# A change to a kernel

A Trainium2 kernel in Tile. Each change is traced through the code before it is run; then its result is given, and at the end why.

## The inputs

From the reference program:

~~~python
D_MODEL = 2048
BATCH = 1
SEQ = 256
DEPTH = 1
CHUNK = 64
Q_BLOCK = 128
EPS = 1e-6
MIX_WIDTH = D_MODEL
N_GROUPS = 4
GROUP_WIDTH = MIX_WIDTH // N_GROUPS
CONV_WIDTH = 3
POOL_WINDOWS = (2, 4, 8, 16)
POOL_GROUP_DIM = GROUP_WIDTH // len(POOL_WINDOWS)
GLA_HEADS = 4
GLA_VALUE_DIM = GROUP_WIDTH // GLA_HEADS
GLA_KEY_DIM = GLA_VALUE_DIM // 2
GLA_RANK = 16
GLA_TAU = 16.0
FOX_HEADS = 4
FOX_HEAD_DIM = GROUP_WIDTH // FOX_HEADS
FOX_GATE_BIAS = 3.0
D_FF = -(-8 * D_MODEL // (3 * 256)) * 256
IN_SPLITS = (
    GROUP_WIDTH, GROUP_WIDTH, GROUP_WIDTH,
    GROUP_WIDTH,
    GLA_HEADS * GLA_KEY_DIM, GLA_HEADS * GLA_KEY_DIM, GROUP_WIDTH, GROUP_WIDTH, GLA_RANK,
    GROUP_WIDTH, GROUP_WIDTH, GROUP_WIDTH, FOX_HEADS,
)
IN_COLS = sum(IN_SPLITS)
kernel_name = 'hybrid_conv_pool_gla_fox_trunk'
_first_inputs = setup_inputs
_narrow_inputs = setup_inputs
~~~

The reference program's inputs, by name, type and shape:

~~~text
x: float32 [1, 256, 2048]
norm_mix_g: float32 [1, 2048]
w_in: float32 [1, 2048, 5140]
conv_w: float32 [1, 3, 1, 512]
pool_w: float32 [1, 4, 128, 128]
pool_scale: float32 [1, 512]
gla_w_decay: float32 [1, 16, 256]
gla_b_decay: float32 [1, 256]
gla_out_g: float32 [1, 128]
fox_q_g: float32 [1, 128]
fox_k_g: float32 [1, 128]
fox_b_f: float32 [1, 4]
w_out: float32 [1, 2048, 2048]
norm_ffn_g: float32 [1, 2048]
w_gate: float32 [1, 2048, 5632]
w_up: float32 [1, 2048, 5632]
w_down: float32 [1, 5632, 2048]
~~~

## The kernel

This version passes the check below.

~~~python
from contextlib import ExitStack
import numpy as np
import concourse.bass as bass
import concourse.tile as tile
from concourse import mybir
from concourse._compat import with_exitstack
F32 = mybir.dt.float32
BF16 = mybir.dt.bfloat16
F32R = mybir.dt.float32r
U8 = mybir.dt.uint8
AF = mybir.ActivationFunctionType
ALU = mybir.AluOpType
AX = mybir.AxisListType
P = 128
T = 256
D = 2048
KT = D // P
FF = 5632
FT = FF // P
EPS = 1e-6
LOOK = 3
AHEAD = 200
WARM = 10
LEVELS = (32, 16, 8, 4, 2, 1)
CB, CC, CH, PU = 0, 512, 1024, 1536
GQ, GK, GV, GG, GA = 2048, 2304, 2560, 3072, 3584
FQ, FK, FV, FGATE = 3600, 4112, 4624, 5136
P_G1, P_G2, P_CONV, P_PSC, P_BDEC, P_OUTG, P_FQG, P_FKG, P_BF = 0, 16, 32, 44, 48, 50, 51, 52, 53
NPAR = 54
C_ID, C_ONE, C_CAUS, C_RST, C_CNT, NCON = 0, 128, 384, 640, 896, 960
def shape_constants():
    c = np.zeros((P, NCON), np.float32)
    i = np.arange(P)
    s, t = i[:, None], i[None, :]
    c[:, C_ID:C_ID + P] = s == t
    c[:, C_ONE:C_ONE + T] = 1.0
    c[:, C_CAUS + P:C_CAUS + T] = np.where(t <= s, 0.0, -1e30)
    c[:, C_RST:C_RST + T] = (np.arange(T) % 64) != 0
    for g in range(4):
        n = 2 << g
        c[:, C_CNT + 16 * g:C_CNT + 16 * (g + 1)] = np.float32(1.0) / np.minimum(np.arange(16) + 1, n).astype(np.float32)
    m = [(s // (2 * h) == t // (2 * h)) & (s // h != t // h) for h in LEVELS]
    m.append((s < 64) & (t >= 64))
    return c, np.stack(m, axis=1).astype(np.float32)
@with_exitstack
def trunk_kernel(ctx: ExitStack, tc: tile.TileContext, a, out):
    nc = tc.nc
    V, S, PE = nc.vector, nc.scalar, nc.tensor
    keep = ctx.enter_context(tc.tile_pool(name="keep", bufs=1))
    wpool = ctx.enter_context(tc.tile_pool(name="wpool", bufs=4))
    ev = ctx.enter_context(tc.tile_pool(name="ev", bufs=2))
    psA = ctx.enter_context(tc.tile_pool(name="psA", bufs=6, space=bass.MemoryType.PSUM))
    psM = ctx.enter_context(tc.tile_pool(name="psM", bufs=2, space=bass.MemoryType.PSUM))
    def acc():
        return psA.tile([P, 512], F32, name="acc")
    def misc():
        return psM.tile([P, 512], F32, name="misc")
    xT = keep.tile([P, KT, T], F32, name="xT")
    par = keep.tile([P, NPAR], F32, name="par")
    con = keep.tile([P, NCON], F32, name="con")
    u = keep.tile([P, KT, 2, T], F32R, name="u")
    rb = keep.tile([P, T], F32, name="rb")
    rcol = keep.tile([P, 2], F32, name="rcol")
    mixer = ExitStack()
    mx = mixer.enter_context(tc.tile_pool(name="mx", bufs=1))
    k4 = mixer.enter_context(tc.tile_pool(name="k4", bufs=7))
    k2 = mixer.enter_context(tc.tile_pool(name="k2", bufs=2))
    msk = mx.tile([P, 7, P], U8, name="msk")
    wdec = mx.tile([16, T], F32, name="wdec")
    poolw = mx.tile([P, 4, P], F32, name="poolw")
    y = mx.tile([P, KT, 2, T], F32R, name="y")
    wsm = y[:, 0:4].rearrange("p a b t -> p (a b t)").rearrange("p (k c) -> p k c", k=KT)
    wsm_raw = k2.tile([P, KT, 20], F32, name="wsm_raw", tag="ar", bufs=2)
    ident = con[:, C_ID:C_ID + P]
    ones = con[:, C_ONE:C_ONE + P]
    staged = {}
    issued = [0]
    total = a["wall"].shape[0]
    def stage_through(n, ahead=AHEAD, parts=1):
        while issued[0] <= min(n, total - 1):
            i = issued[0]
            raw = wpool.tile([P, 1024], F32, name="raw", bufs=3)
            hi = wpool.tile([P, 1024], F32R, name="hi")
            lo = wpool.tile([P, 1024], F32R, name="lo")
            with tc.high_priority(offset=ahead):
                for q in range(parts):
                    c = slice(q * 1024 // parts, (q + 1) * 1024 // parts)
                    nc.sync.dma_start(out=raw[:, c], in_=a["wall"][i][:, c])
                    S.copy(out=hi[:, c], in_=raw[:, c])
                    V.tensor_tensor(out=lo[:, c], in0=raw[:, c], in1=hi[:, c].bitcast(F32), op=ALU.subtract)
            staged[i] = (hi, lo)
            issued[0] += 1
    tasks = []
    used = [0]
    def side(n):
        while n > 0 and tasks:
            try:
                next(tasks[0])
                n -= 1
            except StopIteration:
                tasks.pop(0)
    def next_chunk():
        i = used[0]
        used[0] += 1
        stage_through(i + LOOK)
        return staged.pop(i)
    def block_fm(rhs, order, steps=0, tail=False):
        b = [acc(), acc()]
        n = len(order)
        for c0 in range(0, n, 4):
            hi, lo = next_chunk()
            hi = hi.rearrange("p (k c) -> p k c", k=4)
            lo = lo.rearrange("p (k c) -> p k c", k=4)
            for kk in range(4):
                k = order[c0 + kk]
                first, last = c0 + kk == 0, c0 + kk == n - 1
                if tail:
                    continue
                for m in range(2):
                    cs = slice(m * P, (m + 1) * P)
                    def whole():
                        PE.matmul(b[m], lhsT=hi[:, kk, cs], rhs=rhs[:, k], start=first, stop=last)
                    def rest():
                        PE.matmul(b[m][:, T:], lhsT=lo[:, kk, cs], rhs=rhs[:, k, 0], start=False, stop=False,
                                  skip_group_check=True)
                    for f in (whole, rest) if first else (rest, whole):
                        f()
            if tail:
                turns = [(kk, m) for kk in range(4) for m in range(2)]
                if c0 + 4 == n:
                    turns = [(kk, m) for m in range(2) for kk in range(4)]
                for kk, m in turns:
                    k = order[c0 + kk]
                    cs = slice(m * P, (m + 1) * P)
                    o = b[m][:, :T]
                    PE.matmul(o, lhsT=hi[:, kk, cs], rhs=rhs[:, k, 0], start=c0 + kk == 0, stop=False)
                    PE.matmul(o, lhsT=hi[:, kk, cs], rhs=rhs[:, k, 1], start=False, stop=False)
                    PE.matmul(o, lhsT=lo[:, kk, cs], rhs=rhs[:, k, 0], start=False, stop=c0 + kk == n - 1)
            side(steps)
        return b
    def block_lead():
        b = [acc(), acc()]
        for k0 in range(0, KT, 2):
            if k0 % 4 == 0:
                hi, lo = [v.rearrange("p (k c) -> p k c", k=4) for v in next_chunk()]
            def whole():
                for k in (k0, k0 + 1):
                    for m in range(2):
                        PE.matmul(b[m], lhsT=hi[:, k % 4, m * P:(m + 1) * P], rhs=u[:, k], start=k == 0,
                                  stop=k == KT - 1)
            def rest():
                for k in (k0, k0 + 1):
                    for m in range(2):
                        PE.matmul(b[m][:, T:], lhsT=lo[:, k % 4, m * P:(m + 1) * P], rhs=u[:, k, 0], start=False,
                                  stop=False, skip_group_check=True)
            end = k0 + 2 == KT
            for f in (rest, whole) if end else (whole, rest):
                f()
        return b
    def block_tm(steps=0):
        b = [acc(), acc()]
        for c0 in range(0, KT, 2):
            hi, lo = next_chunk()
            hi = hi.rearrange("p (k c) -> p k c", k=2)
            lo = lo.rearrange("p (k c) -> p k c", k=2)
            for kk in range(2):
                k = c0 + kk
                for t in range(2):
                    ts = slice(t * P, (t + 1) * P)
                    PE.matmul(b[t], lhsT=u[:, k, 0, ts], rhs=hi[:, kk], start=k == 0, stop=False)
                    PE.matmul(b[t], lhsT=u[:, k, 1, ts], rhs=hi[:, kk], start=False, stop=False)
                    PE.matmul(b[t], lhsT=u[:, k, 0, ts], rhs=lo[:, kk], start=False, stop=k == KT - 1)
            side(steps)
        return b
    def halves(bank):
        t1 = ev.tile([P, T], F32, name="t1")
        S.copy(out=t1, in_=bank[:, T:])
        t2 = ev.tile([P, T], F32, name="t2")
        V.tensor_tensor(out=t2, in0=bank[:, :T], in1=t1, op=ALU.add)
        return t2
    def split_into(dst, src):
        S.copy(out=dst[:, 0], in_=src)
        V.tensor_tensor(out=dst[:, 1], in0=src, in1=dst[:, 0].bitcast(F32), op=ALU.subtract)
    def split_scaled(dst, src, scale):
        S.activation(out=dst[:, 0], in_=src, func=AF.Copy, scale=scale)
        V.scalar_tensor_tensor(out=dst[:, 1], in0=src, scalar=scale, in1=dst[:, 0].bitcast(F32),
                               op0=ALU.mult, op1=ALU.subtract)
    def rsqrt_of(dst, src, pool, mul, n):
        v = pool.tile([P, n], F32, name=f"rs_v{n}")
        V.tensor_scalar(out=v, in0=src, scalar1=mul, scalar2=EPS, op0=ALU.mult, op1=ALU.add)
        r = pool.tile([P, n], F32, name=f"rs_r{n}")
        S.activation(out=r, in_=v, func=AF.Sqrt)
        V.reciprocal(out=r, in_=r)
        q = pool.tile([P, n], F32, name=f"rs_q{n}")
        V.tensor_tensor(out=q, in0=r, in1=r, op=ALU.mult)
        V.tensor_tensor(out=q, in0=q, in1=v, op=ALU.mult)
        V.tensor_scalar(out=q, in0=q, scalar1=-0.5, scalar2=1.5, op0=ALU.mult, op1=ALU.add)
        V.tensor_tensor(out=dst, in0=r, in1=q, op=ALU.mult)
    def token_rstd(sq):
        ps = misc()
        for t in range(2):
            PE.matmul(ps[:, t:t + 1], lhsT=sq[:, t * P:(t + 1) * P], rhs=con[:, C_ONE:C_ONE + 1], start=True, stop=True)
        rsqrt_of(rcol, ps[:, 0:2], ev, 1.0 / D, 2)
        yield
        yield
        ps2 = misc()
        for t in range(2):
            dg = ev.tile([P, P], F32, name="dg")
            V.tensor_scalar(out=dg, in0=ident, scalar1=rcol[:, t:t + 1], scalar2=None, op0=ALU.mult)
            PE.matmul(ps2[:, t * P:(t + 1) * P], lhsT=ones, rhs=dg, start=True, stop=True)
        S.copy(out=rb, in_=ps2[:, :T])
        yield
    first = tc.high_priority(offset=1000)
    first.__enter__()
    idle = k2.tile([P, 512], BF16, name="idle", tag="ee", bufs=1)
    V.memset(idle, 0.0)
    S.copy(out=rcol, in_=idle[:, 0:2])
    warm = misc()
    for i in range(WARM):
        PE.matmul(warm, lhsT=idle[:, 0:P], rhs=idle, start=True, stop=True)
    def split_u(k):
        g = par[:, P_G1 + k:P_G1 + k + 1]
        S.activation(out=u[:, k, 0], in_=xT[:, k], func=AF.Copy, scale=g)
        V.scalar_tensor_tensor(out=u[:, k, 1], in0=xT[:, k], scalar=g, in1=u[:, k, 0].bitcast(F32),
                               op0=ALU.mult, op1=ALU.subtract)
    nc.scalar.dma_start(out=par, in_=a["par"])
    V.memset(wsm.bitcast(F32), 0.0)
    for j in range(4):
        for h in (0, 2):
            ks = slice(4 * j + h, 4 * j + h + 2)
            nc.sync.dma_start(out=xT[:, ks], in_=a["xT"][:, ks])
            if h == 0:
                stage_through(j, 0, 2)
            split_u(4 * j + h)
            split_u(4 * j + h + 1)
    nc.sync.dma_start(out=wsm_raw, in_=a["wsm"])
    first.__exit__(None, None, None)
    nc.sync.dma_start(out=con, in_=a["con"])
    nc.sync.dma_start(out=wdec, in_=a["wdec"])
    msk_raw = k4.tile([P, 7, P], F32, name="msk_raw", tag="k4")
    nc.sync.dma_start(out=msk_raw, in_=a["msk"])
    nc.sync.dma_start(out=poolw, in_=a["poolw"])
    sq = mx.tile([P, T], F32, name="sq")
    bs = acc()
    def first_norm():
        for j in range(4):
            part = k4.tile([P, 4, T], F32, name="sqp", tag="k4")
            S.activation(out=part, in_=xT[:, 4 * j:4 * j + 4], func=AF.Square)
            if j == 0:
                total_sq = part
            else:
                V.tensor_tensor(out=total_sq, in0=total_sq, in1=part, op=ALU.add)
            yield
        half = total_sq[:, 0:2]
        V.tensor_tensor(out=half, in0=half, in1=total_sq[:, 2:4], op=ALU.add)
        V.tensor_tensor(out=sq, in0=half[:, 0], in1=half[:, 1], op=ALU.add)
    def split_small():
        for c, w, s0 in ((0, 16, 0), (32, 4, 16)):
            S.copy(out=wsm[:, :, c:c + w], in_=wsm_raw[:, :, s0:s0 + w])
            V.tensor_tensor(out=wsm[:, :, 64 + c:64 + c + w], in0=wsm_raw[:, :, s0:s0 + w],
                            in1=wsm[:, :, c:c + w].bitcast(F32), op=ALU.subtract)
    def log_sigmoid(m, e, part, shape):
        S.activation(out=e, in_=e, func=AF.Exp, scale=-1.0)
        yield
        z = k2.tile(shape, F32, name="lsz", tag="qe", bufs=2)[part]
        V.tensor_scalar(out=z, in0=e, scalar1=2.0, scalar2=None, op0=ALU.add)
        w = k2.tile(shape, F32, name="lsw", tag="ke", bufs=2)[part]
        V.reciprocal(out=w, in_=z)
        yield
        yield
        yield
        yield
        V.tensor_tensor(out=z, in0=e, in1=w, op=ALU.mult)
        V.tensor_tensor(out=w, in0=z, in1=z, op=ALU.mult)
        yield
        V.tensor_scalar(out=e, in0=w, scalar1=1.0 / 13, scalar2=None, op0=ALU.mult)
        for c in (11, 9, 7, 5, 3):
            V.scalar_tensor_tensor(out=e, in0=e, scalar=1.0 / c, in1=w, op0=ALU.add, op1=ALU.mult)
            yield
        V.scalar_tensor_tensor(out=e, in0=e, scalar=1.0, in1=z, op0=ALU.add, op1=ALU.mult)
        V.scalar_tensor_tensor(out=m, in0=e, scalar=-2.0, in1=m, op0=ALU.mult, op1=ALU.add)
        yield
    gqT = k2.tile([P, 2, T], F32, name="gqT", bufs=1)
    gkT = k2.tile([P, 2, T], F32, name="gkT", bufs=1)
    cum = k2.tile([P, 2, T], F32, name="cum", bufs=1)
    pt = [k2.tile([P, 4, P], F32, name=f"pt{i}", bufs=1) for i in range(3)]
    fcum = mx.tile([36, T], F32, name="fcum")
    fmin = mx.tile([36, T], F32, name="fmin")
    fe = mx.tile([36, T], F32, name="fe")
    fhl = [mx.tile([36, T], F32R, name=f"fhl{i}") for i in range(2)]
    sel = mx.tile([36, 512], F32R, name="sel")
    fcol = mx.tile([P, 2, 4], F32, name="fcol")
    fsel = slice(32, 36)
    def gates():
        t1 = k2.tile([36, 512], F32, name="sm1", tag="qe", bufs=2)
        S.copy(out=t1, in_=bs[64:100])
        t2 = k2.tile([36, 512], F32, name="sm2", tag="ke", bufs=2)
        V.tensor_tensor(out=t2, in0=bs[0:36], in1=t1, op=ALU.add)
        z = k2.tile([36, T], F32, name="smz", tag="qe", bufs=2)
        V.tensor_tensor(out=z, in0=t2[:, :T], in1=t2[:, T:], op=ALU.add)
        V.tensor_tensor(out=z, in0=z, in1=rb[0:36], op=ALU.mult)
        yield
        fs = slice(32, 36)
        bf = par[fs, P_BF:P_BF + 1]
        V.tensor_scalar(out=fmin[fs], in0=z[fs], scalar1=bf, scalar2=0.0, op0=ALU.add, op1=ALU.min)
        S.activation(out=fe[fs], in_=z[fs], func=AF.Abs, bias=bf)
        ps = misc()
        for f in range(2):
            PE.matmul(ps[:, f * T:(f + 1) * T], lhsT=wdec[:, f * P:(f + 1) * P], rhs=z[0:16], start=True, stop=True)
        m = k2.tile([P, 2, T], F32, name="gm", tag="ar", bufs=2)
        e = k2.tile([P, 2, T], F32, name="ge", tag="ee", bufs=1)
        for f in range(2):
            bd = par[:, P_BDEC + f:P_BDEC + f + 1]
            pf = ps[:, f * T:(f + 1) * T]
            V.tensor_scalar(out=m[:, f], in0=pf, scalar1=bd, scalar2=0.0, op0=ALU.add, op1=ALU.min)
            S.activation(out=e[:, f], in_=pf, func=AF.Abs, bias=bd)
        yield
        yield from log_sigmoid(m, e, slice(0, P), [P, 2, T])
        for f in range(2):
            V.tensor_tensor_scan(out=cum[:, f], data0=con[:, C_RST:C_RST + T], data1=m[:, f], initial=0.0,
                                 op0=ALU.mult, op1=ALU.add)
        yield
    def forget():
        fs = slice(32, 36)
        yield from log_sigmoid(fmin[fs], fe[fs], fs, [36, T])
        V.tensor_tensor_scan(out=fcum[fs], data0=con[fs, C_ONE:C_ONE + T], data1=fmin[fs], initial=0.0,
                             op0=ALU.mult, op1=ALU.add)
        V.tensor_scalar(out=sel[fs].rearrange("p (h q) -> p h q", h=4),
                        in0=ident[fs, 32:36, None].broadcast_to([4, 4, P]), scalar1=-1.0, scalar2=None, op0=ALU.mult)
        V.tensor_copy(out=fhl[0][fs], in_=fcum[fs])
        V.tensor_tensor(out=fhl[1][fs], in0=fcum[fs], in1=fhl[0][fs].bitcast(F32), op=ALU.subtract)
        yield
        yield
        ps = misc()
        for t in range(2):
            PE.transpose(out=ps[:, t * 4:t * 4 + 4], in_=fcum[fs, t * P:(t + 1) * P], identity=ident[fs, 32:36])
        V.tensor_copy(out=fcol.rearrange("p t h -> p (t h)"), in_=ps[:, 0:8])
        yield
    def scores(qe, ke, pairs):
        banks = [misc(), misc()]
        for n, (st, tt) in enumerate(pairs):
            for h in range(4):
                b = slice(64 * (h % 2), 64 * (h % 2) + 64)
                c = 2 * n + h // 2
                PE.matmul(banks[h % 2][:, c * P:(c + 1) * P], lhsT=ke[b, h // 2, st * P:(st + 1) * P],
                          rhs=qe[b, h // 2, tt * P:(tt + 1) * P], start=True, stop=True)
        return [x[:, :2 * len(pairs) * P].rearrange("p (c t) -> p c t", t=P) for x in banks]
    def gla():
        V.tensor_copy(out=msk, in_=msk_raw)
        a64 = None
        args = [(gqT, gkT)]
        for li in range(9):
            if li < 8:
                ar = k2.tile([P, 2, T], F32, name="ar", bufs=2)
                if li < 6:
                    h = LEVELS[li]
                    cv = cum.rearrange("p f (n two h) -> p (f n) two h", two=2, h=h)
                    av = ar.rearrange("p f (n two h) -> p (f n) two h", two=2, h=h)
                    ref = cv[:, :, 0, h - 1:h].broadcast_to([P, T // h, h])
                    V.tensor_tensor(out=av[:, :, 0], in0=ref, in1=cv[:, :, 0], op=ALU.subtract)
                    V.tensor_tensor(out=av[:, :, 1], in0=cv[:, :, 1], in1=ref, op=ALU.subtract)
                else:
                    cv = cum.rearrange("p f (c t) -> p f c t", c=4)
                    av = ar.rearrange("p f (c t) -> p f c t", c=4)
                    def last(c):
                        return cv[:, :, c, 63:64].broadcast_to([P, 2, 64])
                    if li == 6:
                        for c in (0, 2):
                            V.tensor_tensor(out=av[:, :, c], in0=last(c), in1=cv[:, :, c], op=ALU.subtract)
                            V.tensor_copy(out=av[:, :, c + 1], in_=cv[:, :, c + 1])
                        a64 = av
                    else:
                        V.tensor_tensor(out=av[:, :, 0], in0=a64[:, :, 0], in1=last(1), op=ALU.add)
                        V.tensor_tensor(out=av[:, :, 1], in0=last(1), in1=cv[:, :, 1], op=ALU.subtract)
                        V.tensor_copy(out=av[:, :, 2], in_=cv[:, :, 2])
                        V.tensor_tensor(out=av[:, :, 3], in0=cv[:, :, 3], in1=last(2), op=ALU.add)
                yield
                ee = k2.tile([P, 2, T], F32, name="ee", bufs=1)
                S.activation(out=ee, in_=ar, func=AF.Exp, scale=1.0 / 16)
                qe = k2.tile([P, 2, T], F32, name="qe", bufs=2)
                V.tensor_tensor(out=qe, in0=gqT, in1=ee, op=ALU.mult)
                yield
                ke = k2.tile([P, 2, T], F32, name="ke", bufs=2)
                V.tensor_tensor(out=ke, in0=gkT, in1=ee, op=ALU.mult)
                args.append((qe, ke))
                yield
            if li == 1:
                yield
                yield
            qa, ka = args.pop(0)
            if li < 8:
                for ps, dst in zip(scores(qa, ka, ((0, 0), (1, 1))), pt):
                    if li == 0:
                        V.tensor_tensor(out=dst, in0=ps, in1=ident[:, None, :].broadcast_to([P, 4, P]), op=ALU.mult)
                    else:
                        V.copy_predicated(out=dst, mask=msk[:, li - 1][:, None, :].broadcast_to([P, 4, P]), data=ps)
                    yield
            else:
                for ps, e in zip(scores(qa, ka, ((0, 1),)), range(2)):
                    S.copy(out=pt[2][:, 2 * e:2 * e + 2], in_=ps)
                yield
    def head_rstd(dst, src, n):
        s2 = k2.tile([P, n, P], F32, name="hsq", tag="ar", bufs=2)
        S.activation(out=s2, in_=src, func=AF.Square)
        V.tensor_reduce(out=dst, in_=s2, axis=AX.X, op=ALU.add)
    def gla_out(gv, sgg):
        ob = k4.tile([P, 2, 4, P], F32, name="ob", tag="k4")
        ss = mx.tile([P, 8], F32, name="gss")
        for t in range(2):
            ps = misc()
            for h in range(4):
                o = ps[:, h * P:(h + 1) * P]
                vs = slice(h * P, (h + 1) * P)
                if t == 0:
                    PE.matmul(o, lhsT=pt[h % 2][:, h // 2], rhs=gv[:, 0, vs], start=True, stop=True)
                else:
                    PE.matmul(o, lhsT=pt[2][:, 2 * (h % 2) + h // 2], rhs=gv[:, 0, vs], start=True, stop=False)
                    PE.matmul(o, lhsT=pt[h % 2][:, 2 + h // 2], rhs=gv[:, 1, vs], start=False, stop=True)
            S.copy(out=ob[:, t], in_=ps.rearrange("p (h v) -> p h v", h=4))
            head_rstd(ss[:, 4 * t:4 * t + 4], ob[:, t], 4)
            yield
        rs = mx.tile([P, 8], F32, name="grs")
        rsqrt_of(rs, ss, mx, 1.0 / P, 8)
        yield
        obv = ob.rearrange("p t h v -> p (t h) v")
        V.tensor_tensor(out=sgg, in0=sgg, in1=obv, op=ALU.mult)
        yield
        V.tensor_tensor(out=obv, in0=sgg, in1=rs[:, :, None].broadcast_to([P, 8, P]), op=ALU.mult)
        yield
        yield
        yield
        yield
        og = par[:, P_OUTG:P_OUTG + 1]
        for h in range(4):
            ps = misc()
            for t in range(2):
                PE.transpose(out=ps[:, t * P:(t + 1) * P], in_=ob[:, t, h], identity=ident)
            split_scaled(y[:, 8 + h], ps[:, :T], og)
            yield
    def fox_qk(qk, qkT):
        ss = mx.tile([P, 16], F32, name="fss")
        for i in range(4):
            head_rstd(ss[:, 4 * i:4 * i + 4], qk[i // 2][:, i % 2].rearrange("p (h d) -> p h d", h=4), 4)
            yield
        rs = mx.tile([P, 16], F32, name="frs")
        rsqrt_of(rs, ss, mx, 1.0 / P, 16)
        yield
        for i in range(2):
            qn = k4.tile([P, 8, P], F32, name="qn", tag="k4")
            V.tensor_tensor(out=qn, in0=qk[i].rearrange("p t (h d) -> p (t h) d", h=4),
                            in1=rs[:, 8 * i:8 * i + 8, None].broadcast_to([P, 8, P]), op=ALU.mult)
            yield
            yield
            yield
            qT = k4.tile([P, 4, T], F32, name="qT", tag="k4")
            g = par[:, P_FQG + i:P_FQG + i + 1]
            for h in range(4):
                ps = misc()
                for t in range(2):
                    PE.transpose(out=ps[:, t * P:(t + 1) * P], in_=qn[:, t * 4 + h], identity=ident)
                if i == 0:
                    V.tensor_scalar(out=qT[:, h], in0=ps[:, :T], scalar1=g, scalar2=float(P) ** -0.5,
                                    op0=ALU.mult, op1=ALU.mult)
                else:
                    S.activation(out=qT[:, h], in_=ps[:, :T], func=AF.Copy, scale=g)
                yield
            qkT.append(qT)
    def fox(qkT, fv):
        qT, kT = qkT
        mxv = mx.tile([P, 2, 4], F32, name="mxv")
        sm = mx.tile([P, 2, 4], F32, name="sm")
        fs = slice(32, 36)
        fb = k4.tile([P, 4, T], F32, name="fb", tag="k4")
        for e in range(2):
            ps = misc()
            for h in (2 * e, 2 * e + 1):
                for i in range(2):
                    PE.matmul(ps[:, (h % 2) * T:(h % 2 + 1) * T], lhsT=sel[fs, h * P:(h + 1) * P], rhs=fhl[i][fs],
                              start=i == 0, stop=i == 1)
            S.copy(out=fb[:, 2 * e:2 * e + 2], in_=ps.rearrange("p (h s) -> p h s", h=2))
            yield
        pr = []
        caus = con[:, None, C_CAUS + P:C_CAUS + T].broadcast_to([P, 4, P])
        for t in range(2):
            n = (t + 1) * P
            if t:
                lg = k4.tile([P, 4, n], F32, name="lg1", tag="k4")
            else:
                lg = k2.tile([P, 4, n], F32, name="lg0", tag="ke", bufs=2)
            V.tensor_tensor(out=lg[:, :, t * P:], in0=fb[:, :, t * P:n], in1=caus, op=ALU.add)
            if t:
                V.tensor_copy(out=lg[:, :, :P], in_=fb[:, :, :P])
            yield
            for h in range(4):
                ps = misc()
                PE.matmul(ps[:, :n], lhsT=qT[:, h, t * P:(t + 1) * P], rhs=kT[:, h, :n], start=True, stop=True)
                V.scalar_tensor_tensor(out=lg[:, h], in0=ps[:, :n], scalar=fcol[:, t, h:h + 1], in1=lg[:, h],
                                       op0=ALU.add, op1=ALU.add)
                yield
            V.tensor_reduce(out=mxv[:, t], in_=lg, axis=AX.X, op=ALU.max)
            yield
            yield
            V.tensor_tensor(out=lg, in0=lg, in1=mxv[:, t, :, None].broadcast_to([P, 4, n]), op=ALU.subtract)
            S.activation(out=lg, in_=lg, func=AF.Exp)
            yield
            yield
            V.tensor_reduce(out=sm[:, t], in_=lg, axis=AX.X, op=ALU.add)
            V.reciprocal(out=sm[:, t], in_=sm[:, t])
            yield
            yield
            V.tensor_tensor(out=lg, in0=lg, in1=sm[:, t, :, None].broadcast_to([P, 4, n]), op=ALU.mult)
            pr.append(lg)
            yield
            yield
        yield
        pT0 = k4.tile([P, 4, T], F32, name="pT0", tag="k4")
        pT1 = k2.tile([P, 4, P], F32, name="pT1", tag="qe", bufs=2)
        for h in range(5):
            if h < 4:
                ps = misc()
                PE.transpose(out=ps[:, 0:P], in_=pr[0][:, h], identity=ident)
                PE.transpose(out=ps[:, P:2 * P], in_=pr[1][:, h, 0:P], identity=ident)
                PE.transpose(out=ps[:, 2 * P:3 * P], in_=pr[1][:, h, P:], identity=ident)
                S.copy(out=pT0[:, h], in_=ps[:, :T])
                S.copy(out=pT1[:, h], in_=ps[:, T:T + P])
                yield
            if h:
                ps = misc()
                hs = slice((h - 1) * P, h * P)
                PE.matmul(ps[:, 0:T], lhsT=fv[:, 0, hs], rhs=pT0[:, h - 1], start=True, stop=False)
                PE.matmul(ps[:, P:T], lhsT=fv[:, 1, hs], rhs=pT1[:, h - 1], start=False, stop=True)
                split_into(y[:, 11 + h], ps[:, :T])
                yield
    def pool(pp):
        src = pp
        dfs = []
        for i in range(5):
            if i < 4:
                s = k4.tile([P, 4, 16 + T], F32, name="ps", tag="k4")
                d = 1 << i
                nc.gpsimd.memset(s[:, i:, 0:16], 0.0)
                nc.gpsimd.tensor_tensor(out=s[:, i:, 16:], in0=src[:, i:, 16:], in1=src[:, i:, 16 - d:16 + T - d],
                                        op=ALU.add)
                yield
                src = s
                df = k2.tile([P, T], F32, name="df", tag="ar", bufs=2)
                V.scalar_tensor_tensor(out=df[:, 16:], in0=s[:, i, 32:], scalar=1.0 / (2 * d), in1=pp[:, i, 32:],
                                       op0=ALU.mult, op1=ALU.subtract)
                V.tensor_tensor(out=df[:, :16], in0=s[:, i, 16:32], in1=con[:, C_CNT + 16 * i:C_CNT + 16 * i + 16],
                                op=ALU.mult)
                V.tensor_tensor(out=df[:, :16], in0=df[:, :16], in1=pp[:, i, 16:32], op=ALU.subtract)
                dfs.append(df)
                yield
            if i:
                ps = misc()
                PE.matmul(ps[:, :T], lhsT=poolw[:, i - 1], rhs=dfs[i - 1], start=True, stop=True)
                split_scaled(y[:, 3 + i], ps[:, :T], par[:, P_PSC + i - 1:P_PSC + i])
                yield
    every = list(range(KT))
    def fm(dst, steps, lead=False):
        b = block_lead() if lead else block_fm(u, every, steps)
        def finish():
            for m in range(2):
                V.tensor_tensor(out=dst[m], in0=halves(b[m]), in1=rb, op=ALU.mult)
        if lead:
            return finish
        finish()
    def tm(name, steps, func=AF.Copy):
        d = k4.tile([P, 2, 512], F32, name=name, tag="k4")
        b = block_tm(steps)
        for t in range(2):
            S.activation(out=d[:, t], in_=b[t], func=func, scale=rcol[:, t:t + 1])
        return d
    later = fm([gqT[:, m] for m in range(2)], 0, True)
    def finish_gq():
        yield from first_norm()
        split_small()
        yield from token_rstd(sq)
        later()
        V.tensor_scalar(out=gqT, in0=gqT, scalar1=0.125, scalar2=None, op0=ALU.mult)
        yield
    def small():
        for k in range(KT):
            PE.matmul(bs, lhsT=wsm[:, k], rhs=u[:, k], start=k == 0, stop=k == KT - 1)
        yield
    tasks.append(finish_gq())
    tasks.append(small())
    tasks.append(gates())
    fm([gkT[:, m] for m in range(2)], 2)
    tasks.append(gla())
    gv = tm("gv", 2)
    sgg = tm("sgg", 2, AF.Silu)
    tasks.append(gla_out(gv, sgg.rearrange("p t (h v) -> p (t h) v", h=4)))
    tasks.append(forget())
    fq = tm("fq", 2)
    fk = tm("fk", 2)
    qkT = []
    tasks.append(fox_qk((fq, fk), qkT))
    fv = tm("fv", 2)
    tasks.append(fox(qkT, fv))
    pp = k4.tile([P, 4, 16 + T], F32, name="pp", tag="k4")
    V.memset(pp[:, :, 0:16], 0.0)
    for j in range(2):
        fm([pp[:, 2 * j + m, 16:] for m in range(2)], 2)
    tasks.append(pool(pp))
    cu = k4.tile([P, 4, 2 + T], F32, name="cu", tag="k4")
    V.memset(cu[:, :, 0:2], 0.0)
    for j in range(2):
        fm([cu[:, 2 * j + m, 2:] for m in range(2)], 2)
    for j in range(2):
        hb = k2.tile([P, 2, T], F32, name="hb", tag="ar", bufs=2)
        hb = [hb[:, m] for m in range(2)]
        fm(hb, 2)
        for m in range(2):
            V.tensor_tensor(out=cu[:, 2 * j + m, 2:], in0=cu[:, 2 * j + m, 2:], in1=hb[m], op=ALU.mult)
    cy = k4.tile([P, 4, T], F32, name="cy", tag="k4")
    def conv():
        for i in range(4):
            def wj(j):
                return par[:, P_CONV + 4 * j + i:P_CONV + 4 * j + i + 1]
            V.tensor_scalar(out=cy[:, i], in0=cu[:, i, 2:], scalar1=wj(2), scalar2=None, op0=ALU.mult)
            for j in range(2):
                V.scalar_tensor_tensor(out=cy[:, i], in0=cu[:, i, j:j + T], scalar=wj(j), in1=cy[:, i],
                                       op0=ALU.mult, op1=ALU.add)
                yield
    tasks.insert(0, conv())
    for j in range(2):
        hb = k2.tile([P, 2, T], F32, name="hb", tag="ar", bufs=2)
        hb = [hb[:, m] for m in range(2)]
        fm(hb, 4)
        for m in range(2):
            i = 2 * j + m
            V.tensor_tensor(out=cy[:, i], in0=cy[:, i], in1=hb[m], op=ALU.mult)
            split_into(y[:, i], cy[:, i])
    side(10 ** 6)
    order = list(range(8, 16)) + list(range(4, 8)) + list(range(4))
    for j in range(KT // 2):
        b = block_fm(y, order)
        for m in range(2):
            i = 2 * j + m
            t2 = halves(b[m])
            V.tensor_tensor(out=xT[:, i], in0=t2, in1=xT[:, i], op=ALU.add)
            split_scaled(u[:, i], xT[:, i], par[:, P_G2 + i:P_G2 + i + 1])
            s1 = k2.tile([P, T], F32, name="s1", tag="ar", bufs=2) if i else sq
            nc.gpsimd.tensor_tensor(out=s1, in0=xT[:, i], in1=xT[:, i], op=ALU.mult)
            if i:
                nc.gpsimd.tensor_tensor(out=sq, in0=sq, in1=s1, op=ALU.add)
    mixer.close()
    ffn = ctx.enter_context(tc.tile_pool(name="ffn", bufs=1))
    hT = ffn.tile([P, FT, 2, T], F32R, name="hT")
    def finish_h(j, b):
        gt = halves(b[0])
        V.tensor_tensor(out=gt, in0=gt, in1=rb, op=ALU.mult)
        S.activation(out=gt, in_=gt, func=AF.Silu)
        up = halves(b[1])
        V.tensor_tensor(out=up, in0=up, in1=rb, op=ALU.mult)
        V.tensor_tensor(out=up, in0=up, in1=gt, op=ALU.mult)
        split_into(hT[:, j], up)
        yield
    for j in range(FT):
        if j == 0:
            early = block_fm(u, every)
            tasks += [token_rstd(sq), finish_h(0, early)]
        else:
            tasks.append(finish_h(j, block_fm(u, every, 2)))
            if j > 1:
                side(10)
    side(10)
    for j in range(KT // 2):
        tail = j == KT // 2 - 1
        b = block_fm(hT, list(range(FT)), tail=tail)
        for m in range(2):
            i = 2 * j + m
            t2 = ev.tile([P, T], F32, name="t2") if tail else halves(b[m])
            V.tensor_tensor(out=t2, in0=b[m][:, :T] if tail else t2, in1=xT[:, i], op=ALU.add)
            nc.sync.dma_start(out=out[i * P:(i + 1) * P], in_=t2)
def pack_columns(w, groups, per):
    rows = w.shape[0]
    parts = []
    for cols in groups:
        v = np.concatenate([w[:, lo:hi] for lo, hi in cols], axis=1)
        v = v.reshape(rows // (per * P), per, P, v.shape[1]).transpose(0, 2, 1, 3)
        parts.append(v.reshape(v.shape[0], P, -1))
    return parts
def lay_out(inputs):
    f = {k: np.asarray(v) for k, v in inputs.items()}
    w_in, w_out, w_down = f["w_in"][0], f["w_out"][0], f["w_down"][0]
    w_gu = np.concatenate([f["w_gate"][0], f["w_up"][0]], axis=1)
    a = {}
    a["xT"] = f["x"][0].T.reshape(KT, P, T).transpose(1, 0, 2)
    par = np.zeros((P, NPAR), np.float32)
    par[:, P_G1:P_G1 + KT] = f["norm_mix_g"][0].reshape(KT, P).T
    par[:, P_G2:P_G2 + KT] = f["norm_ffn_g"][0].reshape(KT, P).T
    par[:, P_CONV:P_CONV + 12] = f["conv_w"][0].reshape(12, P).T
    par[:, P_PSC:P_PSC + 4] = f["pool_scale"][0].reshape(4, P).T
    par[:, P_BDEC:P_BDEC + 2] = f["gla_b_decay"][0].reshape(2, P).T
    par[:, P_OUTG] = f["gla_out_g"][0]
    par[:, P_FQG] = f["fox_q_g"][0]
    par[:, P_FKG] = f["fox_k_g"][0]
    par[32:36, P_BF] = f["fox_b_f"][0]
    a["par"] = par
    a["con"], a["msk"] = shape_constants()
    a["wdec"] = f["gla_w_decay"][0]
    a["poolw"] = f["pool_w"][0].transpose(1, 0, 2)
    small = np.concatenate([w_in[:, GA:GA + 16], w_in[:, FGATE:FGATE + 4]], axis=1)
    a["wsm"] = small.reshape(KT, P, 20).transpose(1, 0, 2)
    def wide(c0, n=1):
        return [[(c0 + 256 * i, c0 + 256 * (i + 1))] for i in range(n)]
    parts = pack_columns(w_in, wide(GQ) + wide(GK), 4)
    parts += pack_columns(w_in, [[(c, c + 512)] for c in (GV, GG, FQ, FK, FV)], 2)
    parts += pack_columns(w_in, wide(PU, 2) + wide(CC, 2) + wide(CH, 2) + wide(CB, 2), 4)
    rows = np.concatenate([w_out[1024:], w_out[512:1024], w_out[:512]], axis=0)
    parts += pack_columns(rows, wide(0, 8), 4)
    parts += pack_columns(w_gu, [[(j * P, (j + 1) * P), (FF + j * P, FF + (j + 1) * P)] for j in range(FT)], 4)
    parts += pack_columns(w_down, wide(0, 8), 4)
    a["wall"] = np.concatenate(parts, axis=0)
    return {k: np.ascontiguousarray(v) for k, v in a.items()}
def kernel(**inputs):
    import concourse.bacc as bacc
    from concourse.bass_utils import run_bass_kernel_spmd
    arrays = lay_out(inputs)
    nc = bacc.Bacc("TRN2", target_bir_lowering=False, num_devices=1)
    a = {k: nc.dram_tensor("in_" + k, v.shape, mybir.dt.from_np(v.dtype), kind="ExternalInput").ap()
         for k, v in arrays.items()}
    out = nc.dram_tensor("out_T", (D, T), F32, kind="ExternalOutput").ap()
    with tile.TileContext(nc) as tc:
        trunk_kernel(tc, a, out)
    r = run_bass_kernel_spmd(nc, [{"in_" + k: v for k, v in arrays.items()}], core_ids=[0])
    return np.ascontiguousarray(r.results[0]["out_T"].T)[None]
~~~

## The check

Each version is built for the chip and then run in the instruction-level simulator with its race detector on. The run must end, and the outputs must be finite and agree with the reference within bounds. A version can fail by a data race, a semaphore race, a deadlock, NaN or inf, wrong values, a read of memory that it has not written, or a refusal by the build. The simulator fills memory that was never written with NaN and refuses most reads of bytes that still belong to an earlier tile. Tile gives a tile its slot at its first write; tiles of one tag take their slots in the order in which the code first writes them, while other ready work may be reordered; a deadlock over slots is found when the kernel is built.

## Change 1, to the kernel above

~~~diff
--- before.py
+++ after.py
@@ -79,7 +79,7 @@
     def stage_through(n, ahead=AHEAD, parts=1):
         while issued[0] <= min(n, total - 1):
             i = issued[0]
-            raw = wpool.tile([P, 1024], F32, name="raw", bufs=3)
+            raw = wpool.tile([P, 1024], F32, name="raw", bufs=4)
             hi = wpool.tile([P, 1024], F32R, name="hi")
             lo = wpool.tile([P, 1024], F32R, name="lo")
             with tc.high_priority(offset=ahead):
@@ -90,15 +90,16 @@
                     V.tensor_tensor(out=lo[:, c], in0=raw[:, c], in1=hi[:, c].bitcast(F32), op=ALU.subtract)
             staged[i] = (hi, lo)
             issued[0] += 1
-    tasks = []
+    tasks, others = [], []
     used = [0]
-    def side(n):
-        while n > 0 and tasks:
+    def side(n, queue=tasks):
+        while n > 0 and queue:
             try:
-                next(tasks[0])
+                next(queue[0])
                 n -= 1
             except StopIteration:
-                tasks.pop(0)
+                print('END', used[0], queue[0].__name__, len(queue)-1)
+                queue.pop(0)
     def next_chunk():
         i = used[0]
         used[0] += 1
@@ -137,6 +138,7 @@
                     PE.matmul(o, lhsT=hi[:, kk, cs], rhs=rhs[:, k, 1], start=False, stop=False)
                     PE.matmul(o, lhsT=lo[:, kk, cs], rhs=rhs[:, k, 0], start=False, stop=c0 + kk == n - 1)
             side(steps)
+            side(1, others)
         return b
     def block_lead():
         b = [acc(), acc()]
@@ -171,6 +173,7 @@
                     PE.matmul(b[t], lhsT=u[:, k, 1, ts], rhs=hi[:, kk], start=False, stop=False)
                     PE.matmul(b[t], lhsT=u[:, k, 0, ts], rhs=lo[:, kk], start=False, stop=k == KT - 1)
             side(steps)
+            side(1, others)
         return b
     def halves(bank):
         t1 = ev.tile([P, T], F32, name="t1")
@@ -234,12 +237,11 @@
             split_u(4 * j + h)
             split_u(4 * j + h + 1)
     nc.sync.dma_start(out=wsm_raw, in_=a["wsm"])
+    stage_through(4, 0)
+    nc.sync.dma_start(out=con, in_=a["con"])
+    stage_through(6, 0)
+    nc.sync.dma_start(out=wdec, in_=a["wdec"])
     first.__exit__(None, None, None)
-    nc.sync.dma_start(out=con, in_=a["con"])
-    nc.sync.dma_start(out=wdec, in_=a["wdec"])
-    msk_raw = k4.tile([P, 7, P], F32, name="msk_raw", tag="k4")
-    nc.sync.dma_start(out=msk_raw, in_=a["msk"])
-    nc.sync.dma_start(out=poolw, in_=a["poolw"])
     sq = mx.tile([P, T], F32, name="sq")
     bs = acc()
     def first_norm():
@@ -430,6 +432,7 @@
         yield
         yield
         yield
+        yield
         og = par[:, P_OUTG:P_OUTG + 1]
         for h in range(4):
             ps = misc()
@@ -538,9 +541,9 @@
             if i < 4:
                 s = k4.tile([P, 4, 16 + T], F32, name="ps", tag="k4")
                 d = 1 << i
-                nc.gpsimd.memset(s[:, i:, 0:16], 0.0)
-                nc.gpsimd.tensor_tensor(out=s[:, i:, 16:], in0=src[:, i:, 16:], in1=src[:, i:, 16 - d:16 + T - d],
-                                        op=ALU.add)
+                V.memset(s[:, i:, 0:16], 0.0)
+                V.tensor_tensor(out=s[:, i:, 16:], in0=src[:, i:, 16:], in1=src[:, i:, 16 - d:16 + T - d],
+                                op=ALU.add)
                 yield
                 src = s
                 df = k2.tile([P, T], F32, name="df", tag="ar", bufs=2)
@@ -587,22 +590,25 @@
     tasks.append(small())
     tasks.append(gates())
     fm([gkT[:, m] for m in range(2)], 2)
+    msk_raw = k4.tile([P, 7, P], F32, name="msk_raw", tag="k4")
+    nc.sync.dma_start(out=msk_raw, in_=a["msk"])
     tasks.append(gla())
     gv = tm("gv", 2)
     sgg = tm("sgg", 2, AF.Silu)
     tasks.append(gla_out(gv, sgg.rearrange("p t (h v) -> p (t h) v", h=4)))
     tasks.append(forget())
     fq = tm("fq", 2)
-    fk = tm("fk", 2)
+    fk = tm("fk", 3)
     qkT = []
     tasks.append(fox_qk((fq, fk), qkT))
     fv = tm("fv", 2)
+    nc.sync.dma_start(out=poolw, in_=a["poolw"])
     tasks.append(fox(qkT, fv))
     pp = k4.tile([P, 4, 16 + T], F32, name="pp", tag="k4")
     V.memset(pp[:, :, 0:16], 0.0)
     for j in range(2):
         fm([pp[:, 2 * j + m, 16:] for m in range(2)], 2)
-    tasks.append(pool(pp))
+    others.append(pool(pp))
     cu = k4.tile([P, 4, 2 + T], F32, name="cu", tag="k4")
     V.memset(cu[:, :, 0:2], 0.0)
     for j in range(2):
@@ -623,7 +629,7 @@
                 V.scalar_tensor_tensor(out=cy[:, i], in0=cu[:, i, j:j + T], scalar=wj(j), in1=cy[:, i],
                                        op0=ALU.mult, op1=ALU.add)
                 yield
-    tasks.insert(0, conv())
+    others.append(conv())
     for j in range(2):
         hb = k2.tile([P, 2, T], F32, name="hb", tag="ar", bufs=2)
         hb = [hb[:, m] for m in range(2)]
@@ -633,6 +639,7 @@
             V.tensor_tensor(out=cy[:, i], in0=cy[:, i], in1=hb[m], op=ALU.mult)
             split_into(y[:, i], cy[:, i])
     side(10 ** 6)
+    side(10 ** 6, others)
     order = list(range(8, 16)) + list(range(4, 8)) + list(range(4))
     for j in range(KT // 2):
         b = block_fm(y, order)
~~~

### Trace

**Step 1. The hunks.**
- `raw` goes from bufs=3 to 4: one more 4096 B slot in `wpool`.
- `others` is a second generator list. `side(n, queue=tasks)` gains a host-side `print`.
- `block_fm` and `block_tm` add `side(1, others)` after each chunk.
- `stage_through(4, 0)` and `stage_through(6, 0)` enter the lead-in. The `con` and `wdec` loads move inside high priority.
- `msk_raw` (tag k4) is allocated and loaded after the gk block; `poolw` is loaded after fv.
- `gla_out` has one more yield, and `fk` runs with steps 3.
- The pool sums move from `nc.gpsimd` to `V`.
- `pool(pp)` and `conv()` go to `others`, which is drained after `tasks`.

**Step 2. SBUF bytes.** Per partition, with small tiles padded to 32 B:
- keep: 16384+224+3840+32768+1024+32 = 54272.
- wpool: 3·4·4096 = 49152.
- ev: 2048+2048+1024+192 = 5312.
- mx: 32768 (y) + 896+1024+2048+1024+3072+2048+2048 + 576 of small tiles = 45504.
- k4: 7·4352 = 30464, sized by `pp` at 4·272·4.
- k2: 6144 (gqT, gkT, cum) + 6144 (pt) + 4096 (ar) + 2048 (ee) + 4096 (qe) + 4096 (ke) = 26624.

The total is 211328. The Trainium skill's SBUF page gives 224 − 16 = 208 KiB, or 212992, and calls it approximate. The sum fits with about 1,500 B to spare. In the FFN phase, `hT` is 90112 and the total is 198848. No refusal follows.

**Step 3. Early staging.** Chunks 0 to 6 are issued before `block_lead`, and `hi`/`lo` have 4 slots. Does chunk 4's `S.copy(out=hi...)` block for ever? Its slot is freed by the matmuls of `block_lead` on chunk 0. Those read `u` and hi/lo 0, all written by lines before chunk 4. `raw` 4, 5 and 6 reuse slots whose readers are the splits of chunks 0, 1 and 2. Nothing in block_lead on chunk 0 needs chunk 4, so the wait resolves. Later, `stage_through(i + LOOK)` continues from issued[0]=7.

**Step 4. Moved loads.** `con` is first read in `token_rstd`, after its DMA. `msk_raw` is read at gla's first call, and gla is appended after the load. `poolw` is read in pool, after its load. Each has a writer first. On `V`, `memset` and `tensor_tensor` over SBUF fp32 are legal, and the `s[:, i:, 0:16]` extents are unchanged.

**Step 5. Yield counts for `tasks`.**
- finish_gq: 4+3+1 = 8.
- small: 1.
- gates: 1+1+12+1 = 15, with log_sigmoid at 1+4+1+5+1 = 12.
- gla: 8·5+2+1 = 43.
- gla_out: 2+1+1+5+4 = 13.
- forget: 12+2+1 = 15.
- fox_qk: 4+1+2·(3+4) = 19.

The ends are 8, 9, 24, 67, 80, 95, 114, and fox's first call is number 115.

Calls made by the end of each block: gk 8, gv 24, sgg 40, fq 56, fk 80 (8·3), fv 96, pp 112, cu 128, hb 144, last pair 176. `StopIteration` does not lower n, and the queue never empties before fox. Fox has 2+26+1+8 = 37 yields, so it would end at 151, inside the last pair.

**Step 6. Does conv reach `cy` in time?** Pool has 2+3+3+3+1 = 12 yields, and cu plus hb give `others` 16 calls, so pool would end at the 13th. Conv then receives 4 calls in each final `fm`. Calls 1 to 4 complete cy[:,0] and cy[:,1], and calls 5 to 8 complete cy[:,2] and cy[:,3]. The `cy[:, i]*hb` lines follow each group. In code order the values are right, with no slack.

**Step 7. k4 tiles up to the pool.** Seven slots.
- `sqp` tiles are gone by call 5, and `msk_raw` is released by gla's first call, 25.
- After call 80, `ob`, `gv` and `sgg` have had their last reads, and `fk` is written beside `fq`.
- After 96, `fv` is written, then `pp` by its memset. Live: fq, fk, fv, pp.
- qn(0) is at 101, qT at 104, qn(1) at 108 and kT at 111, with at most five live.
- After 112 comes `V.memset(cu[:, :, 0:2], 0.0)`. Live: fv, pp, qT, qn(1), kT, cu, which is six. qn(1) is last read at 114.

**Step 8. The two queues side by side.** During the cu blocks, each chunk runs `side(2)` and then `side(1, others)`.
- Chunk 1: calls 113 and 114 finish kT. Pool call 1 writes its first sum, s0. Live: fv, pp, qT, kT, cu, s0 (6).
- Chunk 2: call 115 enters fox, and `S.copy(out=fb[:, 2 * e:2 * e + 2]...)` writes `fb` (7). Pool call 2 makes only `df` on tag ar.
- Chunk 3: calls 117 and 118 use `lg0` on tag ke. Pool call 3 allocates s1 and executes `V.memset(s[:, i:, 0:16], 0.0)`, an eighth k4 tile.

Can any of the seven be released without s1?
- s0 is read by `in0=src[:, i:, 16:]`, whose output is s1.
- pp is read by `in1=pp[:, i, 32:]` for i=1 to 3, together with s1 and its successors.
- fb is read by the `lg1` construction. `lg1` is k4 and is first written after s1 in code order.
- qT and kT are read by the t=1 scores, added into `lg1`.
- fv is read by the last fox matmuls, with `pT0`, which is k4 and also later than s1.
- cu is read by conv into `cy`, which is k4 and also later than s1.

No holder can finish. Tiles of one tag are first written in code order, so `lg1`, `pT0` and `cy` cannot overtake s1.

**Step 9. Could a miscount of calls rescue it?** Suppose fox began after s1. s0 would be released, leaving fv, pp, qT, kT, cu, s1, and fb would make seven. Then s2 would again be the eighth, with s1 needed to compute it. The cycle survives a shift of a few calls. In the code before the change, pool ran behind fox on one list, so fv, qT, kT and fb were dead by then.

**Step 10. Remaining places.** The `print` reads `queue[0].__name__`, which a generator has. The extra yield in gla_out only delays the transposes and what follows them in `tasks`. The engine change keeps the same tiles and arithmetic.

**Step 11. Weighing.** Space fits narrowly and the conv order holds exactly. The k4 tag needs eight live tiles at pool call 3 against `bufs=7`, and every release lies behind the blocked write. That holds on every schedule and is met while building, before any value exists. The forecast is a slot deadlock.

Verdict before the run: it deadlocks (chance of passing: 4 in 100).

### Result

The version deadlocked.

~~~text
DeadlockException: Deadlock detected!
Tile ps_1854 (needed by I-1855, InstMemset from kernel.py::544) is waiting for a slot of tag 'k4' of pool 'k4' (bufs=7); all of that tag's slots are held by cu_1749, fb_1810, fv_1320, pp_1497, ps_1783, qT_1611, qT_1730.
Tile t2_2263 (needed by I-2264, InstTensorTensor from kernel.py::182) is waiting for a slot of tag 't2' (without tag= or offset=, a tile's tag is its name) of pool 'ev' (bufs=2); all of that tag's slots are held by t2_2147, t2_2152.
Tile t1_2409 (needed by I-2410, InstTensorCopy from kernel.py::180) is waiting for a slot of tag 't1' (without tag= or offset=, a tile's tag is its name) of pool 'ev' (bufs=2); all of that tag's slots are held by t1_2261, t1_2266.
Tile acc_2538 (needed by I-2546, InstMatmult from kernel.py::123) is waiting for a slot of tag 'acc' (without tag= or offset=, a tile's tag is its name) of pool 'psA' (bufs=6); all of that tag's slots are held by acc_2158, acc_2159, acc_2275, acc_2276, acc_2426, acc_2427.
Tile hi_2563 (needed by I-2566, InstTensorCopy from kernel.py::89) is waiting for a slot of tag 'hi' (without tag= or offset=, a tile's tag is its name) of pool 'wpool' (bufs=4); all of that tag's slots are held by hi_2453, hi_2476, hi_2500, hi_2541.
Tile raw_2670 (needed by I-2673, InstDMACopy from kernel.py::88) is waiting for a slot of tag 'raw' (without tag= or offset=, a tile's tag is its name) of pool 'wpool' (bufs=4); all of that tag's slots are held by raw_2562, raw_2584, raw_2606, raw_2648.
If the tiles on a line above must be live at the same time, raise bufs= for their tag or give some of them another tag.
  line 733, in kernel: with tile.TileContext(nc) as tc:
~~~

## Trying a fix

Step 8 found it: ps_1854, written by the memset at line 544, is s1 at pool call 3. The seven k4 holders are cu_1749, fb_1810, fv_1320, pp_1497, ps_1783 (s0), qT_1611 and qT_1730 (qT and kT). The sums need room outside k4; y[:, 0:4] is idle then.

~~~diff
--- before.py
+++ after.py
@@ -537,8 +537,10 @@
     def pool(pp):
         src = pp
+        room = y[:, 0:4].rearrange("p a b t -> p (a b t)")
         dfs = []
         for i in range(5):
             if i < 4:
-                s = k4.tile([P, 4, 16 + T], F32, name="ps", tag="k4")
+                b0 = 960 * (i % 2)
+                s = room[:, b0:b0 + 4 * (16 + T)].rearrange("p (g t) -> p g t", g=4).bitcast(F32)
                 d = 1 << i
                 V.memset(s[:, i:, 0:16], 0.0)
~~~

Without the sums, k4 peaks at seven: fv, pp, qT, kT, cu, fb and lg1. Even sums occupy elements 0 to 1087; odd sums use groups from 1, elements 1232 to 2047, so neighbours never overlap. wsm is read before pool, and conv results reach y[:, 0:4] afterwards. No space is added. The risks are slicing after bitcast, the narrow total of 211328 bytes, and a fault the deadlock hid. Chance of passing: 85 in 100.

The patched version was refused by the build.

~~~text
DOES NOT COMPILE: [INTERNAL_ERROR] [NCC_INLA001] Unhandled exception with message: === BIR verification failed ===
Reason: Instruction output is consumed by FP32r matmult I-456 but is not rounded to FP32r
Instruction: I-1784
Opcode: TensorTensor
Instruction Source: (TensorTensor: I-1784)Source Kernel "kernel:"File "kernel.py",line 547
Output index: 0
Argument AP:
Access Pattern: [[8192,128],[272,4],[1,256]]
Offset: 16
Memory Location: {y_88}@SB<0,129216>(128x32768)#Internal DebugInfo: <y_88||[128, 16, 2, 256]>
[cut]
~~~

### A second try, on top of the first

The run shows that the patch fell short, not that its cause was wrong: no slot deadlock is reported. I-1784, line 547, is the first pool sum, an fp32 TensorTensor written into y_88 with 272-element rows at offset 16. FP32r matmult I-456 consumes y, likely the one in small() that reads wsm, and the build refuses an unrounded fp32 result there. The message is cut after its memory location. The sums need dead storage outside F32R tiles. gqT, gkT and cum have their last reads in gla, by call 67. Held as one 6144 B tile, they leave a slot that takes a 4352 B sum with no added bytes. Odd sums go there; even ones return to k4.

~~~diff
--- before.py
+++ after.py
@@ -283,7 +283,6 @@
         V.scalar_tensor_tensor(out=m, in0=e, scalar=-2.0, in1=m, op0=ALU.mult, op1=ALU.add)
         yield
-    gqT = k2.tile([P, 2, T], F32, name="gqT", bufs=1)
-    gkT = k2.tile([P, 2, T], F32, name="gkT", bufs=1)
-    cum = k2.tile([P, 2, T], F32, name="cum", bufs=1)
+    gqk = k2.tile([P, 3, 2, T], F32, name="gqk", tag="gqk", bufs=1)
+    gqT, gkT, cum = gqk[:, 0], gqk[:, 1], gqk[:, 2]
     pt = [k2.tile([P, 4, P], F32, name=f"pt{i}", bufs=1) for i in range(3)]
     fcum = mx.tile([36, T], F32, name="fcum")
@@ -537,10 +536,11 @@
     def pool(pp):
         src = pp
-        room = y[:, 0:4].rearrange("p a b t -> p (a b t)")
         dfs = []
         for i in range(5):
             if i < 4:
-                b0 = 960 * (i % 2)
-                s = room[:, b0:b0 + 4 * (16 + T)].rearrange("p (g t) -> p g t", g=4).bitcast(F32)
+                if i % 2:
+                    s = k2.tile([P, 4, 16 + T], F32, name="ps", tag="gqk", bufs=1)
+                else:
+                    s = k4.tile([P, 4, 16 + T], F32, name="ps", tag="k4")
                 d = 1 << i
                 V.memset(s[:, i:, 0:16], 0.0)
~~~

At pool call 3, s1 is off k4, which then holds exactly fv, pp, qT, kT, cu, fb and s0. s2 follows s0. lg1 waits for s2, but s3 has the other tag and needs no k4 slot, so s2 is released. s1 is read out before s3. Space stays at 211328 bytes and every sum is plain F32. The main risks are the slot count around lg1 and a later fault the build had not reached. Chance of passing: 86 in 100.

The patched version passed the check.

The run confirms that the build accepts the two homes for the sums and that the values agree; the patched version was not run on a chip. The patch cures the fault and keeps both queues and `raw` at bufs=4. It gives up the separate slots of gqT, gkT and cum, which are now released together, and s3 must wait for the readers of s1. k4 still has no spare slot around `lg1`. No run tested either hunk alone.

## Why change 1 failed

The deciding rule is the check's own: tiles of one tag are first written in the order in which the code writes them, so a holder that can finish only after the waiting tile itself, or a later tile of that tag, is written cannot free a slot for the waiting one. Before the change, the single list protected these lines, because pool's calls came after fox's.

The refused first try shows a second rule, in a fault that its own patch made: the build does not accept an unrounded fp32 TensorTensor result in a tile that it sees an FP32r matmul consume. Dead bytes of `y` therefore could not hold plain F32 sums, though the time at which they would be used was free. The storage of the gla inputs is F32, and it passed.

On a chip. The build stops while the instructions are being ordered, so no program exists and nothing reaches a chip.

The trace in hindsight. The forecast was right. Step 8 decided it, on the yield counts of Step 5 and the tile list of Step 7, which recount correctly. The failing run stopped before it could test the `cy` order in Step 6. The patched version keeps the total of 211328 B and the same calls to conv, and it passed, so both bear out there. Step 9's shifted order was not run.

To carry over. When a generator that takes slots of a shared tag is moved to a second queue beside another one, count the live tiles of that tag chunk by chunk, and check that some holder can finish without the waiting tile itself and without a tile written after it under the same tag. When a tile is given other storage, check its dtype rules as well as its lifetime.
